# A change to a kernel

A Trainium2 kernel in raw Bass. Each change is traced through the code before it is run; then its result is given, and at the end why.

## The inputs

From the reference program:

~~~python
D_MODEL = 1024
BATCH = 1
SEQ = 256
DEPTH = 1
PLE_DIM = 256
MLA_HEADS = 8
QK_NOPE_DIM = 64
QK_ROPE_DIM = 32
V_HEAD_DIM = 64
Q_LORA_RANK = 384
KV_LORA_RANK = 256
ROPE_THETA = 10000.0
Q_BLOCK = 128
CONV_CHANNELS = 512
CONV_WIDTH = 31
MLA_WIDTH = MLA_HEADS * V_HEAD_DIM
D_MIX = MLA_WIDTH + CONV_CHANNELS
IN_PROJ_DIM = Q_LORA_RANK + KV_LORA_RANK + QK_ROPE_DIM + 2 * CONV_CHANNELS
D_FF = 2816
FFN_CONV_WIDTH = 3
NORM_EPS = 1e-6
DEPTH_2 = 2
CHUNK = 64
N_META = 16
DIFF_HEADS = 4
DIFF_HEAD_DIM = 64
DIFF_V_DIM = 2 * DIFF_HEAD_DIM
FOX_HEADS = 8
FOX_HEAD_DIM = 64
DIFF_QK_W = DIFF_HEADS * 2 * DIFF_HEAD_DIM
DIFF_V_W = DIFF_HEADS * DIFF_V_DIM
FOX_W = FOX_HEADS * FOX_HEAD_DIM
EVEN_IN_W = 2 * DIFF_QK_W + DIFF_V_W + 3 * FOX_W + FOX_HEADS
EVEN_MIX_W = DIFF_V_W + FOX_W
RET_HEADS = 4
RET_QK_DIM = D_MODEL // RET_HEADS
RET_V_DIM = 2 * RET_QK_DIM
RET_QK_W = RET_HEADS * RET_QK_DIM
RET_V_W = RET_HEADS * RET_V_DIM
RET_IN_W = 2 * RET_QK_W + 2 * RET_V_W
def setup_inputs(seed=0):
    out = dict(first_inputs(seed))
    for name, value in second_inputs(seed + 1).items():
        if name != "x":
            out[name + "_2"] = value
    return out
def setup_inputs(seed=0):
    import zlib
    import numpy as np
    out = dict(_drawn_inputs(seed))
    spreads = {}
    factors = {'g_q_a': 4.571,
     'g_kv_a': 3.035,
     'conv_b': 3.192,
     'conv_ln_b': 17.382,
     'ffn_dw_b': 8.0,
     'g_ple': 3.215,
     'diff_lambda_2': 5.55,
     'diff_subln_g_2': 35.53,
     'conv_ln_g': 2.726}
    for name, (base, spread) in spreads.items():
        noise = np.random.default_rng([zlib.crc32(name.encode()), seed]).standard_normal(out[name].shape)
        drawn = base * np.exp(spread * noise) if base else spread * noise
        out[name] = __import__('jax').numpy.asarray(drawn.astype(out[name].dtype))
    for name, factor in factors.items():
        out[name] = (out[name] * factor).astype(out[name].dtype)
    return out
~~~

## The kernel

This version passes the check below. Parts that the changes do not touch are left out, as marked.

~~~python
from contextlib import ExitStack
import numpy as np
import concourse.bass as bass
from concourse import mybir
F32 = mybir.dt.float32
F32R = mybir.dt.float32r
I32 = mybir.dt.int32
ALU = mybir.AluOpType
ACT = mybir.ActivationFunctionType
P = 128
D = 1024
KD = D // P
N1 = 256
# ... lines 14 to 19 left out
CT = CONV_C // P
# ... lines 21 to 71 left out
OUTS = [i for i, (t, d, h, m) in enumerate(UNITS) if not d or m == 1]
ORDER = {i: n for n, i in enumerate(OUTS)}
# ... lines 74 to 127 left out
def build(nc, a, out):
    with ExitStack() as ctx:
# ... lines 130 to 150 left out
        acc1 = sb("acc1", [P, N2])
        acc2 = sb("acc2", [P, N2])
# ... lines 153 to 163 left out
        ones = sb("ones", [P, P])
# ... lines 165 to 215 left out
        cv = m1("cv", [P, CT, N1])
# ... lines 217 to 243 left out
        f0h, f0l = (nc.alloc_sbuf_tensor_at(name, [P, FT2, XS], F32R, offset=f0_at + 4 * n * FT2 * XS)[:, :, 0:N2]
                    for n, name in enumerate(("f0h", "f0l")))
# ... lines 246 to 267 left out
        rsum = (acc1, acc2)
# ... lines 269 to 289 left out
        spread, moments = acc1[:, 0:48].rearrange("p (t n) -> p t n", t=2), acc1[:, 64:68].rearrange("p (t n) -> p t n", t=2)
        log_var, inv_dev = (acc2[:, 2 * n:2 * n + 2] for n in range(2))
# ... lines 292 to 295 left out
        ps_all = ctx.enter_context(nc.psum_tensor("ps", [P, 8, 512], F32))
        ps = [ps_all[:, b, :] for b in range(8)]
# ... lines 298 to 310 left out
        dve_chain, act_chain = sem("dve_chain"), sem("act_chain")
# ... lines 312 to 316 left out
        taps_landed, conv_acc, c_mid = [sem("taps_landed0"), sem("taps_landed1")], sem("conv_acc"), sem("c_mid")
        conv_out, csq_ready, cstat_ready, cvar_ready, cnorm_ready = sem("conv_out"), sem("csq_ready"), sem("cstat_ready"), sem("cvar_ready"), sem("cnorm_ready")
# ... lines 319 to 376 left out
        def _(sp):
# ... lines 378 to 397 left out
            def deep(name, w, depth):
# ... lines 399 to 401 left out
                def turn(i):
                    for u in range(2):
                        for j, kt in enumerate(kts):
# ... lines 405 to 472 left out
            for j, col in enumerate((0, 512, 768)):
# ... lines 474 to 476 left out
            for j, col in enumerate([0, 256, 512, 768, 1024, 1280, 1536, 1792, 2048, 2304, 2560, 2816]):
# ... lines 478 to 486 left out
            deep("ret_out", a["ret_w_out_2"][0], 16)
            loop("ffn_up1", 16, a["ffn_w1_2"][1], KD)
            for j in range(16):
                c, q = C0["ffn_down1"] + j, j % 8
                columns(c, c % 2, a["ffn_w2_2"][1][4 * q * P:(4 * q + 4) * P, :], 4, 512 * (j // 8), 512)
            def store(t, cols):
                sp.dma_start(out[0, P * t:P * t + P, cols], tok[:, t, cols]).then_inc(stored, 16)
            for n, (t, cols) in enumerate(((0, HALF_B), (0, HALF_A), (1, HALF_A), (1, HALF_B))):
                sp.wait_ge(out_ready, n + 1)
                store(t, cols)
            sp.wait_ge(stored, 64)
        @block.gpsimd
        def _(pool):
            nc.gpsimd.memset(ones[:], 1.0).then_inc(set_up, 1)
            nc.gpsimd.memset(ones_row[:], 1.0).then_inc(set_up, 1)
            nc.gpsimd.memset(eps[:, 0:1], EPS1).then_inc(set_up, 1)
            nc.gpsimd.memset(eps[:, 1:2], LN_EPS).then_inc(set_up, 1)
            nc.gpsimd.memset(eps[:, 2:3], 1.0).then_inc(set_up, 1)
            nc.gpsimd.memset(conv_in[:, :, 0:TAPS - 1], 0.0).then_inc(set_up, 1)
            nc.gpsimd.memset(conv_in[:, :, TAPS - 1 + N1:], 0.0).then_inc(set_up, 1)
            nc.gpsimd.memset(cw_rows[:, :, TG - 1, :], 0.0).then_inc(set_up, 1)
            def sums(n, values=None, cols=slice(0, N1), step=1):
                for k in range(0, SUMMED[n], step):
                    pool.wait_ge(sq_ready, KD * n + k + 1)
                    if k == 0:
                        wait(pool, stat_ready, n)
                        if values is not None:
                            nc.gpsimd.tensor_copy(acc1[:, cols], values[:, k, cols])
                        nc.gpsimd.tensor_copy(acc2[:, cols], sq[:, k % 2, cols]).then_inc(acc_ready, 1)
                    else:
                        pool.wait_ge(acc_ready, ACC0[n] + k)
                        if values is not None:
                            nc.gpsimd.tensor_tensor(acc1[:, cols], acc1[:, cols], values[:, k, cols], ALU.add)
                        nc.gpsimd.tensor_tensor(acc2[:, cols], acc2[:, cols], sq[:, k % 2, cols], ALU.add).then_inc(acc_ready, 1)
            sums(S_X)
            pool.dma_start(eye[:], a["c_eye"]).then_inc(const_in, 16)
            pool.dma_start(mask1[:], a["c_mask1"]).then_inc(const_in, 16)
            for m in range(CT):
                pool.wait_ge(g_sig, m + 1)
                nc.gpsimd.tensor_tensor(conv_in[:, m, TAPS - 1:TAPS - 1 + N1], ta[:, m % 2, 0:N1], ra[:, m % 2, 0:N1], ALU.mult)\
                    .then_inc(conv_in_ready, 1)
            pool.wait_ge(conv_in_ready, CT)
            pool.wait_ge(krope_mul, 1)
            nc.gpsimd.tensor_copy(kt_[NOPE:P, :, :], rope_t[NOPE:P, 0, :].unsqueeze(1).broadcast_to([P - NOPE, HEADS, N1])).then_inc(krope_ready, 1)
            pool.wait_ge(krope_ready, 1)
            pool.wait_ge(csq_ready, 2)
            pool.wait_ge(conv_out, 2)
            nc.gpsimd.tensor_tensor(acc1[:, 0:N1], cv[:, 0, :], cv[:, 1, :], ALU.add)
            nc.gpsimd.tensor_tensor(acc2[:, 0:N1], sq6[:, 0, :], sq6[:, 1, :], ALU.add).then_inc(conv_acc, 1)
            pool.wait_ge(csq_ready, 3)
            pool.wait_ge(conv_out, 3)
# ... lines 538 to 547 stand in the diff
            pool.wait_ge(mm_done, CHUNK_END[c - 2])
            pool.wait_ge(w_hi_ready, 2 * c)
            for s in range(2):
                nc.gpsimd.tensor_copy(w_half(whi, c, s), raw_half(raw, c, s)).then_inc(w_hi_ready, 1)
            pool.wait_ge(cnorm_ready, 1)
            for m in range(CT):
                nc.gpsimd.tensor_tensor(cv[:, m, :], cv[:, m, :], mu[:, 0:N1], ALU.subtract).then_inc(c_mid, 1)
            pool.wait_ge(cnorm_ready, 2)
            for m in (2, 3):
                pool.wait_ge(c_mid, CT)
                nc.gpsimd.tensor_tensor(cv[:, m, :], cv[:, m, :], musq[:, 0:N1], ALU.mult).then_inc(c_mid, 1)
            for m in range(CT):
                pool.wait_ge(c_hi, m + 1)
                nc.gpsimd.tensor_tensor(x1l[:, 4 + m, :], sq6[:, m, :], f32(x1h[:, 4 + m, :]), ALU.subtract).then_inc(c_ready, 1)
            pool.dma_start(f_bias[:], a["even_f_bias_2"].rearrange("a b -> b a")).then_inc(gates_in, 16)
            pool.dma_start(wf[:], a["even_w_in_2"][0].rearrange("(k p) n -> p k n", p=P)[:, :, 3072:3080]).then_inc(gates_in, 16)
            sums(S_MIX)
            sums(S_PRE, step=2)
            def gated(i):
                for u in range(2):
                    m = 2 * i + u
                    pool.wait_ge(ge_ready, m + 1)
                    wait(pool, f_ready, m - 1)
                    nc.gpsimd.tensor_tensor(fa[:, u, 0:N1], ra[:, 2 + u, 0:N1], ta[:, u, 0:N1], ALU.mult).then_inc(f_mul, 1)
                    if u == 1 or not is_first(i):
                        gated_low(m - 1, 1 - u)
            def gated_low(m, u):
                pool.wait_ge(f_hi, m + 1)
                nc.gpsimd.tensor_tensor(f1l[:, at(m), :], fa[:, u, 0:N1], f32(f1h[:, at(m), :]), ALU.subtract).then_inc(f_ready, 1)
            repeat(pool, FT // 2, gated)
            gated_low(FT - 1, (FT - 1) % 2)
            sums(S_E)
            sums(S_FFN)
            def alibi_of(hd, done):
                pool.wait_ge(mm_done, done)
                pool.dma_start(alibi[:, hd], a["c_alibi"][:, hd]).then_inc(const_in, 16)
            alibi_of(0, E0["ple_gate"] + 1)
            pool.wait_ge(near_in, 48)
            for t in (0, 2):
                nc.gpsimd.memset(ve[64:P, t, :], 0.0).then_inc(rows_set, 1)
            pool.wait_ge(rows_set, 2)
            nc.gpsimd.tensor_tensor(sel[:, :], ident[:, 0:8], ident[:, 32:40], ALU.add).then_inc(rows_set, 1)
            pool.wait_ge(rows_set, 3)
            for n0 in range(0, N2, P):
                ins = nc.gpsimd.tensor_scalar(fgs[:, n0:min(n0 + P, N2)], ones[:, 0:min(P, N2 - n0)], 0.0, None, ALU.mult)
            ins.then_inc(rows_set, 1)
            alibi_of(1, E0["ple_gate"] + 3)
            alibi_of(2, E0["ple_gate"] + 4)
            pool.wait_ge(h_ready, 2 * KD)
            pool.wait_ge(rows_set, 4)
            nc.gpsimd.memset(e_mem[64:P, 4 * N2:4 * N2 + 6 * P], 0.0).then_inc(rows_set, 1)
# ... lines 599 to 666 left out
            for hd in range(RH):
                for q in range(1, 4):
# ... lines 669 to 671 left out
                    nc.gpsimd.tensor_tensor(rsum[hd % 2][:, LAST], rsum[hd % 2][:, LAST], rsq[:, n % 2, LAST], ALU.add).then_inc(rsum_ready, 1)
# ... lines 673 to 680 left out
            for n, name in enumerate(("ln_g_2", "ln_b_2")):
# ... lines 682 to 684 left out
        def _(act):
# ... lines 686 to 744 left out
            def raw_columns(j):
                for n, name in enumerate(("ln_g_2", "ln_b_2")):
# ... lines 747 to 780 left out
            for j, width in enumerate((QLORA, KVLORA)):
# ... lines 782 to 793 left out
            for m in range(CT):
                if m >= 2:
                    split_rope_at(C0["q"] + m - 2, 3 * 4, QHEAD, 2 * 4)
                act.wait_ge(g_scaled, m + 1)
                wait(act, conv_in_ready, m - 1)
                A(ra[:, m % 2, 0:N1], tb[:, m % 2, 0:N1], ACT.Sigmoid).then_inc(g_sig, 1)
            act.wait_ge(pt_done, 1)
            A(ph[:, :, :], ps[5][:, :].rearrange("p (k n) -> p k n", k=2), ACT.Copy).then_inc(p_hi, 1)
            for j in range(4):
                act.wait_ge(mm_done, E0["q"] + j + 1)
                A(qt[0:NOPE, 2 * j:2 * j + 2, :], both("q", j)[0:NOPE], ACT.Copy).then_inc(q_ready, 1)
                if j == 1:
                    split_heads_at(C0["kv"])
            for j in range(2):
                act.wait_ge(mm_done, E0["kv"] + j + 1)
                for m in range(2):
                    ins = A(kt_[0:NOPE, 4 * j + m:4 * j + 4:2, :], both("kv", j)[NOPE * m:NOPE * m + NOPE], ACT.Copy)
                ins.then_inc(k_ready, 1)
            nc.scalar.preload_act_table_set("natural_log_exp_and_others")
            act.wait_ge(mm_done, E0["kv"] + 3)
            for t in range(2):
                A(v1[:, t, :], ps[2 * ((P0["kv"] + 2) % 2) + t][:, :], ACT.Copy).then_inc(v_ready, 1)
            def conv_square(m):
                act.wait_ge(conv_out, m + 1)
                A(sq6[:, m, :], cv[:, m, :], ACT.Square).then_inc(csq_ready, 1)
            for i in range(LOOP1):
                if T1_LAG <= i < 16 + T1_LAG:
                    u = i - T1_LAG
                    n = UNITS1[u][0] + 1
                    act.wait_ge(t_done, u + 1)
                    wait(act, pv_done, u - 1)
                    A(pt1[:, u % 2, 0:n, :], ps[TURNED[u % 2]][:, 0:n * P].rearrange("p (k n) -> p k n", k=n), ACT.Copy).then_inc(pT_ready, 1)
                if i < 16:
                    w = P * (UNITS1[i][0] + 1)
                    act.wait_ge(max_ready, i + 1)
                    wait(act, t_done, i - 3)
                    A(p1[:, i % 4, 0:w], s1[:, i % 2, 0:w], ACT.Exp, bias=small[:, i, 1:2], scale=-1.0,
                      accum_out=small[:, i, 2:3]).then_inc(p_exp, 1)
                for m in range(CT):
                    if i == taps_done(m):
                        conv_square(m)
                if i in PLE_HI_AT:
                    split_aside(C0["ple"], pw_hi, PLE_HI_AT.index(i))
                if i in MIX_HI_AT:
                    split_at(C0["mix_out"], (MIX_HI_AT.index(i),))
                if i == CSTAT_AT + 1:
                    act.wait_ge(cstat_ready, 1)
                    link(A(mu[:, 0:N1], ps[6][:, 0:N1], ACT.Copy, scale=1.0 / CONV_C))
                    A(musq[:, 0:N1], mu[:, 0:N1], ACT.Square).then_inc(cnorm_ready, 1)
                if i == CSTAT_AT + 3:
# ... lines 844 to 850 stand in the diff
                    first, last, t = O_TILES[n]
                    act.wait_ge(ot1_done, n + 1)
                    A(x1h[:, first:last, P * t:P * t + P], ps[O_BANK[n]][:, P * first:P * last].rearrange("p (k n) -> p k n", n=P), ACT.Copy).then_inc(o_hi, 1)
                if i in (18, 19):
                    pair = ((0, 1), (2, 3))[i - 18]
                    for m in pair:
                        act.wait_ge(cn_ready, m + 1) if m < 2 else act.wait_ge(c_mid, CT + m - 1)
                        A(sq6[:, m, :], cv[:, m, :], ACT.Silu, bias=c2("conv_ln_b", m), scale=c2("conv_ln_g", m)).then_inc(silu_ready, 1)
                    for m in pair:
                        act.wait_ge(silu_ready, m + 1)
                        A(x1h[:, 4 + m, :], sq6[:, m, :], ACT.Copy).then_inc(c_hi, 1)
            nc.scalar.preload_act_table_set("natural_log_exp_and_others")
            act.wait_ge(w_hi_ready, 2 * (C0["mix_out"] + 2))
            def e_out(j):
                act.wait_ge(mm_done, E0["ple"] + j + 1)
                for m in range(2):
                    ins = A(e[:, 2 * j + m, :], ps[e_bank(j) + m][:, 0:N1], ACT.Copy)
                ins.then_inc(e_late, 1)
            for j in range(4):
                if j == 2:
                    split_aside(C0["gate_up"], fw_hi, 0)
                    split_aside(C0["gate_up"], fw_hi, 1)
                elif j < 2:
                    split_at(C0["mix_out"] + j + 2)
                for m in range(2):
                    if j < 3:
                        squares(S_MIX, 2 * j + m, y[:, 2 * j + m, 0:N1])
                    else:
                        squares(S_MIX, 2 * j + m, ps[2 * ((P0["mix_out"] + j) % 2) + m][:, 0:N1], done=E0["mix_out"] + 4)
            split_at(C0["gate_up"] + 1)
            rms(S_MIX)
            e_out(1)
            e_out(2)
            for k in range(KD):
                act.wait_ge(tile_ready, TILES[S_PRE] + k + 1)
                A(x1h[:, k, :], h[:, k, META:], ACT.Copy, scale=c1("g_ffn_pre", k)).then_inc(xh_ready, 1)
                squares(S_PRE, k, h[:, k, META:])
                if k == 0:
                    e_out(3)
                if k in (3, 5):
                    c = C0["gate_up"] + 2
                    split_hi(c % 2, c // 2, CHUNK_END[C0["mix_out"] + 2], (k // 2 - 1,))
            rms(S_PRE)
            nc.scalar.preload_act_table(ACT.Gelu_apprx_tanh)
            def gelu_at(m, u):
                act.wait_ge(taps_ready, m + 1)
                A(ra[:, 2 + u, 0:N1], tb[:, u, 0:N1], ACT.Gelu_apprx_tanh, bias=col2[:, at(3 * FT + m)]).then_inc(ge_ready, 1)
            def gated_high(m, u):
                act.wait_ge(f_mul, m + 1)
                A(f1h[:, at(m), :], fa[:, u, 0:N1], ACT.Copy).then_inc(f_hi, 1)
# ... lines 901 to 1036 left out
            for c in range(8):
                for k, i in enumerate(WITH[c]):
# ... lines 1039 to 1156 left out
        def _(dve):
# ... lines 1158 to 1223 left out
            def angle():
# ... lines 1225 to 1227 left out
                link(V.tensor_scalar(ang[R, 1, :], ang[R, 0, :], turn[R, 1:2], turn[R, 2:3], ALU.mult, ALU.add))
                link(V.tensor_scalar(ang[R, 1, :], ang[R, 1, :], magic, None, ALU.add))
                link(V.tensor_scalar(ang[R, 1, :], ang[R, 1, :], magic, None, ALU.subtract))
            def angle_rest():
                link(V.scalar_tensor_tensor(ang[R, 2, :], ang[R, 1, :], -p_1, ang[R, 0, :], ALU.mult, ALU.add))
                link(V.scalar_tensor_tensor(ang[R, 2, :], ang[R, 1, :], -p_2, ang[R, 2, :], ALU.mult, ALU.add))
                link(V.scalar_tensor_tensor(ang[R, 2, :], ang[R, 1, :], -p_3, ang[R, 2, :], ALU.mult, ALU.add))
                link(V.tensor_scalar(ang[R, 2, :], ang[R, 2, :], turn[R, 3:4], turn[R, 4:5], ALU.add, ALU.min))
                V.tensor_scalar(ang[R, 2, :], ang[R, 2, :], -3.1415925, None, ALU.max).then_inc(ang_ready, 1)
            def columns_out():
# ... lines 1238 to 1241 left out
                for j in range(2):
                    V.tensor_tensor_reduce(var[0:1, 64 * j:64 * j + 64], lam_rows[:, 128 * j:128 * j + 64], lam_rows[:, 128 * j + 64:128 * j + 128],
                                           1.0, 0.0, ALU.mult, ALU.add, lam_s[:, j:j + 1]).then_inc(lam_sum, 1)
# ... lines 1245 to 1288 left out
                query_rope(0)
            conv_input(3, first_rope)
            def tap_columns(m):
                shape = [P, TG * TS, 32]
                V.tensor_tensor(diag[m], eye[:, :].unsqueeze(1).broadcast_to(shape),
                                cw[:, TG * TS * m:TG * TS * (m + 1)].unsqueeze(2).broadcast_to(shape), ALU.mult).then_inc(diag_ready, 1)
            for j in range(1, 4):
                query_rope(j)
                if j == 1:
                    split_heads_at(C0["kv"])
            dve.wait_ge(p_hi, 1)
            V.tensor_tensor(pl[:, :, :], ps[5][:, :].rearrange("p (k n) -> p k n", k=2), f32(ph[:, :, :]), ALU.subtract).then_inc(p_ready, 1)
            link(V.tensor_tensor(rope_t[R, 0, :], qkv[R, 5, :], trig, ALU.mult))
            V.tensor_copy(rope_t[NOPE:QHEAD, 1, :], rope_t[QHEAD:P, 0, :])
            link(V.tensor_copy(rope_t[QHEAD:P, 1, :], rope_t[NOPE:QHEAD, 0, :]))
            V.tensor_tensor(rope_t[R, 0, :], rope_t[R, 0, :], rope_t[R, 1, :], ALU.add).then_inc(krope_mul, 1)
            dve.wait_ge(lam_exp, 1)
            link(V.tensor_tensor(lam_s[:, 5:6], lam_s[:, 2:3], lam_s[:, 3:4], ALU.subtract))
            V.tensor_scalar(lam_s[:, 4:5], lam_s[:, 5:6], LAM_INIT, None, ALU.add).then_inc(lam_one, 1)
            dve.wait_ge(const_in, 32)
            for m in range(CT):
                tap_columns(m)
            def conv_evac(m):
                dve.wait_ge(conv_pe, m + 1)
                V.tensor_scalar(cv[:, m, :], ps[7 - m % 2][:, 0:N1], c2("conv_b", m), None, ALU.add).then_inc(conv_out, 1)
            for i in range(LOOP1):
                if i < 16:
                    w = P * (UNITS1[i][0] + 1)
                    dve.wait_ge(s_done, i + 1)
                    wait(dve, p_exp, i - 1)
                    V.tensor_tensor_reduce(s1[:, i % 2, 0:w], ps[SCORES[i % 2]][:, 0:w], mask1[:, N1 - w:N1], -SC1, 3.0e38,
                                           ALU.add, ALU.min, small[:, i, 1:2]).then_inc(max_ready, 1)
                for m in range(CT):
                    if i == taps_done(m):
                        conv_evac(m)
                if 1 <= i < 17:
                    u = i - 1
                    dve.wait_ge(p_exp, u + 1)
                    V.reciprocal(small[:, u, 3:4], small[:, u, 2:3]).then_inc(p_sum, 1)
                if N1_LAG <= i < 16 + N1_LAG:
                    u = i - N1_LAG
                    t, hd = UNITS1[u]
                    dve.wait_ge(pv_done, u + 1)
                    dve.wait_ge(p_sum, u + 1)
                    V.tensor_scalar(o_tok[:, t, VDIM * hd:VDIM * hd + VDIM], ps[2 + u % 2][:, 0:VDIM], small[:, u, 3:4], None,
                                    ALU.mult).then_inc(o_norm, 1)
                if i in PLE_LO_AT:
                    split_aside(C0["ple"], pw_hi, pw_lo, (PLE_LO_AT.index(i),))
                if i in MIX_LO_AT:
                    n = MIX_LO_AT.index(i)
# ... lines 1339 to 1344 stand in the diff
                    m = (i - CSTAT_AT - 4) // 2
                    dve.wait_ge(c_mid, m + 1)
                    V.tensor_tensor(cv[:, m, :], cv[:, m, :], musq[:, 0:N1], ALU.mult).then_inc(cn_ready, 1)
                if i == FIRST_E_AT[-1] + 1:
                    dve.wait_ge(e_first, 1)
                    V.tensor_copy(e[:, 0:2, :], ps[6][:, :].rearrange("p (k n) -> p k n", k=2)).then_inc(e_copied, 1)
                if i in LO1_AT:
                    n = LO1_AT.index(i)
                    first, last, t = O_TILES[n]
                    dve.wait_ge(o_hi, n + 1)
                    lo, hi = (x[:, first:last, P * t:P * t + P] for x in (x1l, x1h))
                    V.tensor_tensor(lo, ps[O_BANK[n]][:, P * first:P * last].rearrange("p (k n) -> p k n", n=P), f32(hi), ALU.subtract).then_inc(o_ready, 1)
            split_at(C0["mix_out"] + 1, (1,))
            def post_norm(n, gain, done, signal, posts, between=None):
                base, gain_in, x0 = done
                dve.wait_ge(rstd_ready, n + 1)
                for k in range(KD + 1):
                    if between is not None:
                        between(k)
                    if k < KD:
                        if k >= 2:
                            dve.wait_ge(signal, base + k - 1)
                        V.scalar_tensor_tensor(ta[:, k % 2, 0:N1], y[:, k, 0:N1], c1(gain, k), rstd[:, n % 3, 0:N1],
                                               ALU.mult, ALU.mult).then_inc(post_ready, 1)
                    if k >= 1:
                        x_low(x0, k - 1, h[:, k - 1, META:], gain_in and c1(gain_in, k - 1))
                    if k < KD:
                        dve.wait_ge(post_ready, posts + k + 1)
                        V.tensor_tensor(h[:, k, META:], h[:, k, META:], ta[:, k % 2, 0:N1], ALU.add).then_inc(signal, 1)
            for j in range(4):
                dve.wait_ge(mm_done, E0["mix_out"] + j + 1)
                for m in range(2):
                    if j == 3:
                        dve.wait_ge(sq_ready, KD * S_MIX + 2 * j + m + 1)
                    V.tensor_copy(y[:, 2 * j + m, 0:N1], ps[2 * ((P0["mix_out"] + j) % 2) + m][:, 0:N1]).then_inc(tile_ready, 1)
                if j == 1:
                    dve.wait_ge(lam_done, 1)
                    link(V.tensor_scalar(neg_lam[:, :], ps[4][:, 0:1], -1.0, None, ALU.mult))
                if j < 3:
                    split_at(C0["mix_out"] + j + 2)
            V.memset(gt[:, :, 0:2], 0.0)
            split_at(C0["gate_up"] + 1, (0,))
            split_at(C0["gate_up"] + 1, (1,))
            post_norm(S_MIX, "g_mix_post", (TILES[S_PRE], "g_ffn_pre", X_FFN), tile_ready, 0)
            split_at(C0["gate_up"] + 2)
            r_pre = rstd[:, S_PRE % 3, 0:N1]
            dve.wait_ge(rstd_ready, S_PRE + 1)
            def gate_up(i):
                for u in range(2):
                    m = 2 * i + u
# ... lines 1395 to 1404 left out
                    V.scalar_tensor_tensor(fa[:, 2 + u, 0:N1], gt[:, u, 1:1 + N1], col2[:, at(FT + m)], ra[:, u, 0:N1],
                                           ALU.mult, ALU.add).then_inc(t1_ready, 1)
                    dve.wait_ge(t1_ready, m + 1)
                    V.scalar_tensor_tensor(tb[:, u, 0:N1], gt[:, u, 2:2 + N1], col2[:, at(2 * FT + m)], fa[:, 2 + u, 0:N1],
                                           ALU.mult, ALU.add).then_inc(taps_ready, 1)
# ... lines 1410 to 1438 left out
            def residual(n, name, per, j, x0, cols):
                def columns(i):
                    if i > 0:
                        return
                    if j < 3:
                        dve.wait_ge(gb_hi, j + 1)
                        for c, gain in enumerate(("ln_g_2", "ln_b_2")):
# ... lines 1446 to 1449 left out
                def put(k, bank):
                    V.scalar_tensor_tensor(y[:, k, cols], h[:, k, cols], ALPHA, bank[:, 0:size(cols)], ALU.mult, ALU.add).then_inc(tile_ready, 1)
# ... lines 1452 to 1458 left out
            for j in range(4):
                for k in (2 * j, 2 * j + 1):
# ... lines 1461 to 1463 left out
                    V.tensor_tensor(h[:, k, META:], h[:, k, META:], ta[:, k % 2, 0:N1], ALU.add).then_inc(h_ready, 1)
# ... lines 1465 to 1486 left out
            V.tensor_scalar(fg[:, 0, :], ps[7][0:8, 0:N2], f_bias[:, 0:1], None, ALU.add).then_inc(fz_ready, 1)
            def forget_gates(i):
                if i == GATES + 1:
                    dve.wait_ge(fl_ready, 1)
                    link(V.scalar_tensor_tensor(fg[:, 1, :], fg[:, 0, :], 0.0, fg[:, 3, :], ALU.min, ALU.subtract))
                    link(V.tensor_tensor_scan(fg[:, 2, :], ones_row[:, :], fg[:, 1, :], 0.0, ALU.mult, ALU.add))
# ... lines 1493 to 1497 left out
            def even_unit(i):
                forget_gates(i)
                diff_norm(i - NORM)
                if i < len(UNITS):
# ... lines 1502 to 1506 left out
                    V.tensor_tensor_reduce(s2[0:n, i % 2, 0:w], ps[score_bank(i)][0:n, 0:w], mask, -SC2, 3.0e38,
                                           ALU.add, ALU.min, small[0:n, i, 1:2]).then_inc(u_max, 1)
                if 1 <= i <= len(UNITS):
# ... lines 1510 to 1515 left out
                    if diff and m == 1:
                        link(V.tensor_tensor(inv, inv, neg_lam[0:n, :], ALU.mult))
                        dve.wait_ge(u_alone, ORDER[u] + 1)
                        V.scalar_tensor_tensor(pu, pu, inv, p2[(u - 1) % P2][0:n, 0:w], ALU.mult, ALU.add).then_inc(u_pn, 1)
# ... lines 1520 to 1537 left out
            def even_value_tiles(c):
                v = VALUE_CHUNKS.index(c)
                dve.wait_ge(even_v_turned, v + 1)
                for t, (q0, n) in enumerate(TOK):
                    V.tensor_copy(ve[0:n, t, 256 * v:256 * v + 256], ps[2 * (c % 2) + t // 2][0:n, 256 * (t % 2):256 * (t % 2) + 256]).then_inc(ve_ready, 1)
            for c in range(8):
                for k, i in enumerate(WITH[c]):
# ... lines 1545 to 1563 left out
            def layer_apply(n, j, k, cols):
                V.tensor_tensor(y[:, at(k), cols], y[:, at(k), cols], mu[:, cols], ALU.add).then_inc(sub_ready, 1)
                dve.wait_ge(sub_ready, KD * j + k + 1)
                V.tensor_tensor(y[:, at(k), cols], y[:, at(k), cols], rstd[:, n % 3, cols], ALU.mult).then_inc(norm_ready, 1)
            def raw_tiles(event, bank, slot, n, done, used, cols):
# ... lines 1569 to 1571 left out
                for m in range(2):
                    V.scalar_tensor_tensor(ta[:, m, cols], mu[:, cols], ps[bank + m][:, w:w + 1], ps[bank + m][:, 0:w], ALU.mult, ALU.add).then_inc(raw_sub, 1)
# ... lines 1574 to 1669 left out
            def token_rows(t, cols):
                half = cols.start // 512
                b, c0 = 2 * ((P0["ffn_down1"] + half) % 2) + t, cols.start % 512
                return V.scalar_tensor_tensor(tok[:, t, cols], tok[:, t, cols], ALPHA, ps[b][:, c0:c0 + size(cols)], ALU.mult, ALU.add)
# ... lines 1674 to 1677 left out
            def scaled(t, cols):
                V.scalar_tensor_tensor(tok[:, t, cols], tok[:, t, cols], inv_dev[:, t:t + 1], gains[:, 1, cols], ALU.mult, ALU.add).then_inc(out_ready, 1)
# ... lines 1680 to 1707 left out
            link(V.tensor_tensor(tok[:, 1, B_LAST], tok[:, 1, B_LAST], ps[4][:, 0:256], ALU.add))
# ... lines 1709 to 1716 left out
        def _(pe):
            T = nc.tensor
            rows_x, rows_q, rows_o, rows_e, rows_r, rows_f = (xh, xl), (qxh, qxl), (xoh, xol), (xeh, xel), (xrh, xrl), (f0h, f0l)
            rows_x1, rows_f1, rows_g1 = (x1h, x1l), (f1h, f1l), (g1h, g1l)
            def three(dst, w, x, first, last):
                T.matmul(dst, w[0], x[0], start=first, stop=False)
                T.matmul(dst, w[0], x[1], start=False, stop=False)
                return T.matmul(dst, w[1], x[0], start=False, stop=last)
# ... lines 1725 to 1727 left out
            def product(c, slot, outs, x, at_x, cols, kt=KD, k0=0, first=True, last=True, ready=None, order=None, half_at=None, beside=None):
                order = order or range(kt)
                halves = 0
                for n, k in enumerate(order):
# ... lines 1732 to 1761 left out
            def outputs_deep(name, n, at_x, x, depth, ready, behind=None):
                kts = [min(8, depth - 8 * j) for j in range((depth + 7) // 8)]
                for i in range(0, 2):
                    for u in range(2):
                        pe.wait_ge(tile_ready, TILES[n] + 4 * i + 2 * u - 2)
                        for q, kt in enumerate(kts):
# ... lines 1768 to 1772 left out
            def stat(n, cols=None):
# ... lines 1774 to 1776 left out
                sums = [(ps[5], acc1, lambda k: y[:, k, cols])] if cols is not None else []
                sums.append((ps[4], acc2, lambda k: sq[:, k % 2, at_x]))
                for bank, total, _ in sums:
                    ins = T.matmul(bank[:, 0:size(at_x)], ones[:, :], total[:, at_x], start=True, stop=not rest)
                for k in rest:
                    pe.wait_ge(sq_ready, KD * n + k + 1)
                    for bank, _, tiles in sums:
                        ins = T.matmul(bank[:, 0:size(at_x)], ones[:, :], tiles(k), start=False, stop=k == KD - 1)
                ins.then_inc(stat_ready, 1)
            TOK1 = slice(0, N1)
            def warm(n, bank=3):
                for _ in range(n):
                    T.matmul(ps[bank][:, 0:P], ones[:, :], ones[:, :], start=True, stop=True)
# ... lines 1790 to 1792 left out
            T.transpose(ps[0][:, 0:KD], g_rows[:, :], ident[0:KD, 0:KD]).then_inc(cols_t, 1)
            for k in range(KD):
# ... lines 1795 to 1797 left out
                for t in range(2):
                    ins = T.transpose(ps[4 + k % 4][:, P * t:P * t + P], xt[:, t, P * k:P * k + P], ident[:, :])
# ... lines 1800 to 1802 left out
            def others():
                pe.wait_ge(small_in, 16 * (len(ROWS2) + len(ROWS1) + 6))
                T.transpose(ps[7][:, 0:R2N], rows2[:, :], ident[0:R2N, 0:R2N])
                T.transpose(ps[7][:, 2 * P:2 * P + R1N], rows1[:, :], ident[0:R1N, 0:R1N])
                for m in range(CT):
                    for g in range(TG):
                        at0 = P + TS * (TG * m + g)
                        ins = T.transpose(ps[7][:, at0:at0 + TS], cw_rows[:, TG * m + g, :, :].rearrange("i j c -> i (j c)"), ident[0:TS, 0:TS])
                ins.then_inc(cols_t, 1)
                for k in range(KD):
                    ins = T.transpose(ps[5][:, META * k:META * k + META], meta_rows[:, P * k:P * k + P], ident[0:META, 0:META])
                ins.then_inc(meta_done, 1)
            def late_rows():
                pe.wait_ge(pos_in, 48)
                pe.wait_ge(meta_ready, 1)
                for kt in range(2):
                    for t in range(2):
                        ins = T.transpose(ps[5][:, N1 * kt + P * t:N1 * kt + P * t + P], pt[:, t, P * kt:P * kt + P], ident[:, :])
# ... lines 1821 to 1837 left out
            for m in range(CT):
                pe.wait_ge(qkv_ready, 4 + 2 * m) if m < 2 else pe.wait_ge(g_scaled, m - 1)
                product(C0["conv_in"] + m, (C0["conv_in"] + m) % 2, pair("conv_in", m, N1), rows_x1, TOK1, 256).then_inc(mm_done, 1)
                if m == 0:
                    pe.wait_ge(cols_ready, 3)
                    for t in range(5):
                        j, n = (0, t) if t < 3 else (1, t - 3)
                        pe.wait_ge(sq6_ready, t + 1)
                        ins = T.matmul(ps[6 + j][:, 0:N1], ones[:, :], sq6[:, t, :], start=n == 0, stop=n == (2, 1)[j])
# ... lines 1847 to 1858 left out
            def conv_taps(first, last):
                for n in range(first, min(CT * TS, last)):
# ... lines 1861 to 1866 left out
                    for g in range(TG):
                        ins = T.matmul(ps[7 - m % 2][32 * g:32 * g + 32, 0:N1], diag[m][:, TS * g + i, :], taps_in[:, m, g, TG * i:TG * i + N1],
# ... lines 1869 to 1880 left out
                        ins = three(dst, tile(c, D * k + 2 * P * j + col, P), [v[:, 3 + k, TOK1] for v in rows_q], k == 0, k == 1)
                ins.then_inc(mm_done, 1)
            pe.wait_ge(k_ready, 1)
            b = 2 * ((P0["kv"] + 2) % 2)
            for t in range(2):
                for k in range(2):
                    wv = tile(c, D * k + HEADS * NOPE, HEADS * VDIM)
                    xv = [v[:, 3 + k, P * t:P * t + P] for v in rows_q]
                    ins = three(ps[b + t][:, :], xv, wv, k == 0, k == 1)
            ins.then_inc(mm_done, 1)
            pe.wait_ge(lrstd_ready, 2)
            conv_taps(0, TAPS_BEFORE)
            pe.wait_ge(k_ready, 2)
            pe.wait_ge(krope_ready, 1)
            pe.wait_ge(q_ready, 4)
            pe.wait_ge(qrope_ready, 4)
            def scores(i):
                t, hd = UNITS1[i]
                wait(pe, max_ready, i - 1)
                T.matmul(ps[SCORES[i % 2]][:, 0:P * (t + 1)], qt[:, hd, P * t:P * t + P], kt_[:, hd, 0:P * (t + 1)],
                         start=True, stop=True).then_inc(s_done, 1)
            def mixed(k):
                pe.wait_ge(o_ready, 2 + k // 2) if k < 4 else pe.wait_ge(c_ready, k - 3)
            def mix(j, *tiles, first=False, last=False):
                c = C0["mix_out"] + j
                return product(c, c % 2, pair("mix_out", j, N1), rows_x1, TOK1, 256, kt=len(tiles), order=tiles, first=first, last=last, ready=mixed)
            pe.wait_ge(p_ready, 1)
            def e_product(j, dst, m, ks=(0, 1)):
                w0 = N1 * j + P * m
                for k in ks:
                    ins = three(dst, (pw_hi[:, D * k + w0:D * k + w0 + P], pw_lo[:, D * k + w0:D * k + w0 + P]), (ph[:, k, :], pl[:, k, :]), k == 0, k == 1)
                return ins
            scores(0)
            for i in range(LOOP1):
                if i + 1 < 16:
                    scores(i + 1)
                if T1_LAG <= i < 16 + T1_LAG:
                    u = i - T1_LAG
                    pe.wait_ge(p_exp, u + 1)
                    pe.wait_ge(v_ready, 2)
                    wait(pe, pT_ready, u - 1)
                    for b in range(UNITS1[u][0] + 1):
                        ins = T.transpose(ps[TURNED[u % 2]][:, P * b:P * b + P], p1[:, u % 4, P * b:P * b + P], ident[:, :])
                    ins.then_inc(t_done, 1)
                if V1_LAG <= i < 16 + V1_LAG:
                    u = i - V1_LAG
                    t, hd = UNITS1[u]
                    pe.wait_ge(pT_ready, u + 1)
                    wait(pe, o_norm, u - 1)
                    for b in range(t + 1):
                        ins = T.matmul(ps[2 + u % 2][:, 0:VDIM], pt1[:, u % 2, b, :], v1[:, b, VDIM * hd:VDIM * hd + VDIM],
# ... lines 1932 to 1941 stand in the diff
                    n = FIRST_E_AT.index(i)
                    if n == 0:
                        pe.wait_ge(cvar_ready, 1)
                        pe.wait_ge(w_lo_ready, 2 * (C0["ple"] + 1))
                    ins = e_product(0, ps[6][:, N1 * (n // 2):N1 * (n // 2) + N1], n // 2, (n % 2,))
                    if n == 3:
                        ins.then_inc(e_first, 1)
                if i == 18:
                    pe.wait_ge(max_ready, 16)
                    mix(0, 0, 1, first=True)
                if i in TURN1_AT:
                    n = TURN1_AT.index(i)
                    first, last, t = O_TILES[n]
                    pe.wait_ge(o_norm, O_NEED[n])
                    pe.wait_ge(conv_out, CT)
                    wait(pe, o_ready, n)
                    for k in range(first, last):
                        ins = T.transpose(ps[O_BANK[n]][:, P * k:P * k + P], o_tok[:, t, P * k:P * k + P], ident[:, :])
                    ins.then_inc(ot1_done, 1)
            mix(1, 0, 1, first=True)
            mix(0, 2, 3)
            mix(1, 2, 3)
            mix(0, 4, 5, 6, 7, last=True).then_inc(mm_done, 1)
            mix(1, 4, 5, 6, 7, last=True).then_inc(mm_done, 1)
            pe.wait_ge(meta_ready, 1)
            pe.wait_ge(lam_one, 1)
            pe.wait_ge(pT_ready, 16)
            T.matmul(ps[4][:, 0:1], ones[0:1, :], lam_s[:, 4:5], start=True, stop=True).then_inc(lam_done, 1)
            c = C0["mix_out"]
            for j in (2, 3):
                pe.wait_ge(tile_ready, TILES[S_MIX] + 2 * j - 2)
                product(c + j, (c + j) % 2, pair("mix_out", j, N1), rows_x1, TOK1, 256).then_inc(mm_done, 1)
            pe.wait_ge(e_copied, 1)
            for j in range(1, 4):
                pe.wait_ge(tile_ready, TILES[S_MIX] + 4 + 2 * j) if j < 3 else pe.wait_ge(o_ready, 3)
                for m in range(2):
                    ins = e_product(j, ps[e_bank(j) + m][:, 0:N1], m)
                ins.then_inc(mm_done, 2 if j == 1 else 1)
                if j == 1:
                    stat(S_MIX)
            def slot_tile(c):
                return lambda at0: tile(c, at0, P)
            def two_chunks(name, weights, ready, free, beside=None):
                c = C0[name]
                def step(u, k):
                    if name == "ple_gate" and u == 1:
                        pe.wait_ge(gate_lo, 1)
                    elif k % 4 == 0:
                        pe.wait_ge(w_lo_ready, 2 * (c + u) + 1 + k // 4)
                    for dst, col, _ in pair(name, u, N1):
                        ins = three(dst, weights[u](256 * k + col), [v[:, k, TOK1] for v in rows_x1], k == 0, k == KD - 1)
# ... lines 1993 to 2004 left out
            def pre_stat(k):
# ... lines 2006 to 2009 left out
                T.matmul(ps[4][:, 0:N1], ones[:, :], sq[:, k % 2, TOK1], start=k == 1, stop=False).then_inc(acc_ready, 1)
                if k == KD - 1:
                    T.matmul(ps[4][:, 0:N1], ones[:, :], acc2[:, TOK1], start=False, stop=True).then_inc(stat_ready, 1)
# ... lines 2013 to 2024 left out
            for j in range(4):
                pe.wait_ge(gv_scaled, FT - 1 + j) if j < 2 else pe.wait_ge(tile_ready, TILES[S_FFN] + 2 * j - 2)
                for q, kt in enumerate(kts):
# ... lines 2028 to 2047 left out
            for k in range(KD):
                ins = T.matmul(ps[7][0:8, 0:N2], wf[:, k, :], h[:, k, :], start=k == 0, stop=k == KD - 1)
            ins.then_inc(fb_done, 1)
            def scores(i):
# ... lines 2052 to 2065 left out
                T.matmul(s, qs[:, unit, q0:q0 + n], ks[:, unit, 0:w], start=True, stop=False)
                ins = T.matmul(s, ql(unit)[:, q0:q0 + n], ks[:, unit, 0:w], start=False, stop=diff)
                if not diff:
                    ins = T.matmul(s, sel[:, hd:hd + 1].broadcast_to([P, n]), fgs[:, 0:w], start=False, stop=True)
                ins.then_inc(u_s_done, 1)
            def even_unit(i):
# ... lines 2072 to 2078 left out
                if i >= T_LAG and i - T_LAG in ORDER:
# ... lines 2080 to 2085 left out
                    for b in range(t + 1):
                        k0, kn = TOK[b]
                        ins = T.transpose(ps[6 + o % 2][0:kn, P * b:P * b + rows], p2[(i - T_LAG) % P2][0:rows, k0:k0 + kn], ident[0:rows, 0:rows])
                    ins.then_inc(u_t_done, 1)
                if i >= V_LAG and i - V_LAG in ORDER:
# ... lines 2091 to 2100 left out
                    for b in range(t + 1):
                        ins = T.matmul(dst, ve[:, b, v0:v0 + P], pt2[o % PT2][:, b, 0:nq], start=b == 0, stop=b == t)
                    ins.then_inc(u_pv, 1)
                hd = i - NORM - 1
                if 0 <= hd < 4:
# ... lines 2106 to 2109 left out
                    T.matmul(ps[1][:, 0:N2], ones[:, :], oasq[:, hd, :], start=True, stop=True).then_inc(oastat, 1)
            def even_value_turn(c):
                v = VALUE_CHUNKS.index(c)
                pe.wait_ge(even_v_out, 2 * v + 2)
                for m in range(2):
                    for t, (q0, n) in enumerate(TOK):
                        ins = T.transpose(ps[2 * (c % 2) + t // 2][0:n, 256 * (t % 2) + P * m:256 * (t % 2) + P * m + P], tb[:, m, q0:q0 + n], ident[:, :])
# ... lines 2117 to 2121 left out
            for c in range(8):
# ... lines 2123 to 2125 left out
                for n, ins in enumerate(qkv_products(chunk, chunk % 2, 2 * (c % 2), rows_e)):
                    if n + 1 == steps:
                        ins.then_inc(mm_done, 1)
                    for k, i in enumerate(WITH[c]):
# ... lines 2130 to 2159 left out
            def value_turn(j, u):
                pe.wait_ge(vt_ready, 2 * j + 2)
                wait(pe, rv_ready, 3 * (j - 1) + 1)
                for m in range(2):
                    for t, (q0, n, _) in enumerate(KEYS):
                        ins = T.transpose(ps[4 + 2 * u + t // 2][0:n, 256 * (t % 2) + P * m:256 * (t % 2) + P * m + P],
# ... lines 2166 to 2184 left out
            def ret_scores(hd):
                for st in range(3):
# ... lines 2187 to 2189 left out
                    for kt in range(2):
                        ins = T.matmul(ps[4 + u % 2][0:sn, tq:N2], rqk[:, hd, 2 + kt, t0:t0 + sn], rqk[:, hd, kt, tq:N2], start=kt == 0, stop=kt == 1)
                    ins.then_inc(rs_done, 1)
            def ret_stat(hd):
                pe.wait_ge(rsum_ready, 3 * hd + 3)
                wait(pe, r_rstd_ready, hd - 1)
                T.matmul(ps[RSTAT[hd]][:, 0:N1], ones[:, :], rsum[hd % 2][:, LAST], start=True, stop=True).then_inc(rstat, 1)
            ret_scores(0)
            value_turn(7, 1)
            for hd in range(RH):
# ... lines 2200 to 2204 left out
                for q in range(4):
                    n = 4 * hd + q
                    wait(pe, ro_ready, n - 1)
                    for st in range(3):
                        _, sn, t0 = KEYS[st]
                        ins = T.matmul(ps[6 + n % 2][:, t0 - META:N1], rv[:, st, RV * hd + P * q:RV * hd + P * q + P], rs[:, hd % 2, st, t0:N2],
# ... lines 2211 to 2221 left out
            def h_turn():
                pe.wait_ge(hn_ready, 3 * KD)
                for t in range(2):
                    for k in range(KD):
                        ins = T.transpose(ps[4 + 2 * t + k // 4][:, P * (k % 4):P * (k % 4) + P], h[:, k, META + P * t:META + P * t + P], ident[:, :])
                ins.then_inc(h_turned, 1)
            def last_down(j, k, tokens, c0=0, cols=512, apart=None):
                kt, half = 4 * (j % 8) + k, j // 8
                w = tile(C0["ffn_down1"] + j, 512 * k + c0, cols)
                for t in tokens:
# ... lines 2232 to 2235 left out
                    T.matmul(dst, f1h[:, kt, at_t], w[0], start=first, stop=False)
                    T.matmul(dst, f1l[:, kt, at_t], w[0], start=False, stop=False)
                    ins = T.matmul(dst, f1h[:, kt, at_t], w[1], start=False, stop=kt == FT2 - 1)
# ... lines 2239 to 2267 left out
def constants():
# ... lines 2269 to 2275 left out
    for t, (q0, n) in enumerate(TOK):
# ... lines 2277 to 2282 left out
    for t, (k0, n, first) in enumerate(KEYS):
# ... lines 2284 to 2308 left out
~~~

## The check

Each version is built for the chip and then run in the instruction-level simulator with its race detector on. The run must end, and the outputs must be finite and agree with the reference within bounds. A version can fail by a data race, a semaphore race, a deadlock, NaN or inf, wrong values, a read of memory that it has not written, or a refusal by the build. The simulator fills memory that was never written with NaN and refuses most reads of bytes that still belong to an earlier tile. The race detector takes semaphore waits and drains, with what follows from them, as order. Queue order serves between TensorE's matmuls and transposes, except in the row-tile case below; on another engine it does not order a compute instruction's write after an earlier compute instruction's read, whatever the distance. It also counts as data races, when nothing orders them, two engines on one PSUM bank and 32-partition quadrant, reads included; two matmuls from different row tiles of one tiling mode into one bank and quadrant; and two Pool instructions in which different Q7 cores both read or both write the same 16 partitions, the cores being counted from each operand's start partition. A wait on an engine's compute instruction covers its earlier compute instructions. Most reads of SBUF or PSUM bytes last written under another tensor's name are refused, padding included.

## Change 1, to the kernel above

~~~diff
--- before.py
+++ after.py
@@ -538,10 +538,10 @@
             pool.wait_ge(conv_acc, 1)
             nc.gpsimd.tensor_tensor(acc1[:, 0:N1], acc1[:, 0:N1], cv[:, 2, :], ALU.add)
             nc.gpsimd.tensor_tensor(acc2[:, 0:N1], acc2[:, 0:N1], sq6[:, 2, :], ALU.add).then_inc(conv_acc, 1)
-            pool.wait_ge(csq_ready, 4)
             pool.wait_ge(conv_out, 4)
             pool.wait_ge(conv_acc, 2)
-            nc.gpsimd.tensor_tensor(acc1[:, 0:N1], acc1[:, 0:N1], cv[:, 3, :], ALU.add)
+            nc.gpsimd.tensor_tensor(acc1[:, 0:N1], acc1[:, 0:N1], cv[:, 3, :], ALU.add).then_inc(conv_acc, 1)
+            pool.wait_ge(csq_ready, 4)
             nc.gpsimd.tensor_tensor(acc2[:, 0:N1], acc2[:, 0:N1], sq6[:, 3, :], ALU.add).then_inc(conv_acc, 1)
             c = C0["mix_out"] + 1
             pool.wait_ge(raw_landed[c % 2], 32 * (c // 2 + 1))
@@ -844,7 +844,7 @@
                     act.wait_ge(cvar_ready, 1)
                     link(A(lnv[:, 0:N1], var[:, 0:N1], ACT.Ln, bias=eps[:, 0:1]))
                     A(musq[:, 0:N1], lnv[:, 0:N1], ACT.Exp, scale=-0.5).then_inc(cnorm_ready, 1)
-                if i == 16:
+                if i == 17:
                     nc.scalar.preload_act_table(ACT.Silu)
                 if i in HI1_AT:
                     n = HI1_AT.index(i)
@@ -1339,6 +1339,7 @@
                     split_at(C0["mix_out"] + n // 2, (n % 2,))
                 if i == CSTAT_AT + 2:
                     dve.wait_ge(cnorm_ready, 1)
+                    dve.wait_ge(cstat_ready, 2)
                     V.scalar_tensor_tensor(var[:, 0:N1], ps[6][:, N1:2 * N1], 1.0 / CONV_C, musq[:, 0:N1], ALU.mult, ALU.subtract).then_inc(cvar_ready, 1)
                 if i in (CSTAT_AT + 4, CSTAT_AT + 6):
                     dve.wait_ge(cnorm_ready, 2)
@@ -1932,10 +1933,9 @@
                                        start=b == 0, stop=b == t)
                     ins.then_inc(pv_done, 1)
                 if i == CSTAT_AT + 1:
-                    pe.wait_ge(conv_acc, 3)
-                    for n0, x in ((0, acc1), (N1, acc2)):
-                        ins = T.matmul(ps[6][:, n0:n0 + N1], ones[:, :], x[:, 0:N1], start=True, stop=True)
-                    ins.then_inc(cstat_ready, 1)
+                    for n, x in enumerate((acc1, acc2)):
+                        pe.wait_ge(conv_acc, 3 + n)
+                        T.matmul(ps[6][:, N1 * n:N1 * n + N1], ones[:, :], x[:, 0:N1], start=True, stop=True).then_inc(cstat_ready, 1)
                 if i % 2 == 0:
                     conv_taps(TAPS_BEFORE + TAPS_BESIDE * i, TAPS_BEFORE + TAPS_BESIDE * (i + 2))
                 if i in FIRST_E_AT:
~~~

### Trace

1. The hunks in order.
 - Pool, line 538: the wait `csq_ready, 4` moves below the acc1 add of tile 3. That add now increments `conv_acc` itself, so its final count becomes 4. Buffers: `acc1`, `acc2`, `cv`, `sq6`.
 - ACT, line 844: the Silu table preload moves from i == 16 to i == 17.
 - DVE, line 1339: `dve.wait_ge(cstat_ready, 2)` is added before the read of `ps[6][:, N1:2 * N1]`.
 - PE, line 1932: the two statistic matmuls into bank 6 now wait `conv_acc` 3 and 4 separately, and each increments `cstat_ready`, so its count goes from 1 to 2.

2. Pool counts. The first pair gives `conv_acc` 1 and the second gives 2; then `pool.wait_ge(conv_acc, 2)`, the acc1 add gives 3 and the acc2 add gives 4. Does the earlier acc1 add lose an order? It reads `cv[:, 3, :]`, covered by `pool.wait_ge(conv_out, 4)`, and acc1 from the second pair, covered by wait 2. It does not read `sq6`. The acc2 add reads `sq6[:, 3, :]` after `csq_ready, 4`, and its old acc2 is covered by wait 2. The two adds touch separate tensors, with every operand starting at partition 0, so each Q7 core stays on its own partitions. All operands are SBUF, legal for Pool. Closed.

3. Can the increments to 3 and 4 be confused by a waiter? Both come from Pool in program order, and the second is also gated by `csq_ready, 4`. The first matmul, waiting 3, reads only acc1; the second, waiting 4, reads only acc2. The count 3 therefore stands for the acc1 add, and 4 covers both. Closed. `cstat_ready` is likewise incremented only by two TensorE matmuls, which complete in program order per the Trainium skill's TensorE page.

4. Deadlock? PE at i = CSTAT_AT + 1 waits 4, which needs `csq_ready` 4, from ACT's `conv_square(3)` at i == taps_done(3). Before the change, PE's wait for 3 already needed `csq_ready` 4 through Pool, so the need is the same as before. DVE's wait for 2 follows a wait on `cnorm_ready`, which comes from ACT after `cstat_ready` 1. Neither PE's second matmul nor Pool's last add waits on DVE's `cvar_ready`. No new cycle.

5. ACT preload. The Exp with `p1` runs while i < 16, and the Ln and Exp of the variance run at CSTAT_AT + 3. Silu runs at i in (18, 19), after the preload at 17. `CSTAT_AT` is in the left-out lines, but a later preload cannot come before a Ln that the earlier one followed; Copy is filler in every set. Closed.

6. PSUM bank 6. The PE sequence is now: wait 3, matmul to `ps[6][:, 0:256]`, `cstat_ready` = 1; wait 4, matmul to `ps[6][:, 256:512]`, `cstat_ready` = 2. The ACT reader is unchanged: `act.wait_ge(cstat_ready, 1)` then `A(mu[:, 0:N1], ps[6][:, 0:N1], ACT.Copy, scale=1.0 / CONV_C)`. N1 = 256 and F32, so both halves share one 2 KiB bank, 512 columns. The matmul with `ones` [P, P] writes all 128 partitions, thus all four quadrants, and ACT reads all four.

7. Does something order ACT's read against the second matmul? Read after matmul: ACT waits only for 1, which the first matmul meets; it has no wait for 2. Matmul after read: the second matmul waits for `conv_acc` 4, from Pool's acc2 add, which needs `csq_ready` 4, the `conv_square(3)` on ACT. Pool does not wait on the mu copy there: its `cnorm_ready, 1` wait stands after the adds. So neither direction is ordered. The columns are disjoint, but the Trainium skill's PSUM page says that two engines on one bank and quadrant collide even at disjoint columns, and it calls for guarding by bank. The old code incremented `cstat_ready` only after the second matmul, and that closed this pair. The finding stands: a PSUM bank conflict.

8. The DVE read. It waits `cstat_ready` 2, so it follows both matmuls, and `cnorm_ready` 1 from the Square after the mu copy, so it follows ACT's read too. Each matmul has start=True and stop=True, and clearing the bits leaves the first half's data intact. Later e products in bank 6 wait `cvar_ready, 1` at n == 0. Closed.

9. Weighing. Counts, tables, accumulation bits and Pool sums hold. The single fault is ACT's copy of bank 6 after `cstat_ready` 1 beside TensorE's second matmul into the same bank and quadrants, with no order on any schedule. The race detector counts such a pair whatever the columns. Forecast: a data race on PSUM bank 6.

Verdict before the run: it fails with a data race (chance of passing: 4 in 100).

### Result

The version failed with a data race.

~~~text
PsumBankConflict: PSUM bank conflict (core 0): Activation READ(ps) and the earlier PE WRITE(ps) both use PSUM bank 6, partitions 0-31, and nothing orders them: the earlier instruction is PE instruction #692 and engine Activation is only synchronized with PE instructions through #691.
Prior Instruction I-7376 :  PE Matmult wait:S[conv_acc]>=4 out=[dt.float32@ps_set+3328:[[4096, 128], [1, 256]]] in=[dt.float32@acc2_set:[[272, 128], [1, 256]], dt.float32@ones_set:[[128, 128], [1, 128]]] start_tensor_calc=True stop_tensor_calc=True tile_size=(128, 128) tile_position=(0, 0)  update:S[cstat_ready]++1
Current Instruction I-1817 : ACT Activation wait:S[cstat_ready]>=1 out=[dt.float32@mu_set:[[272, 128], [1, 256]]] in=[dt.float32@ps_set+3072:[[4096, 128], [1, 256]], 0, 0.001953125, 0] func=ActivationFunctionType.Copy  update:S[act_chain]++1
~~~

## Trying a fix

Step 7 found this fault. The prior instruction, PE #692, is the second statistic matmul, waiting `conv_acc` >= 4 and writing `ps` from 3328; ACT's Copy into `mu` reads from 3072 after `cstat_ready` >= 1, which reaches only #691. ACT must wait for 2 before reading bank 6, partitions 0-31 included.

~~~diff
--- before.py
+++ after.py
@@ -838,5 +838,5 @@
                     split_at(C0["mix_out"], (MIX_HI_AT.index(i),))
                 if i == CSTAT_AT + 1:
-                    act.wait_ge(cstat_ready, 1)
+                    act.wait_ge(cstat_ready, 2)
                     link(A(mu[:, 0:N1], ps[6][:, 0:N1], ACT.Copy, scale=1.0 / CONV_C))
                     A(musq[:, 0:N1], mu[:, 0:N1], ACT.Square).then_inc(cnorm_ready, 1)
~~~

Count 2 comes only after both matmuls, so ACT's copy follows every statistic write to bank 6, and DVE's read still follows that copy through `cnorm_ready`. The split Pool adds and the early first matmul remain. Neither matmul waits for the copy, and the original single increment imposed the same dependence on both sums, so no new cycle appears. The moved Silu preload is the small remaining risk, since some table users stand in left-out lines. Chance of passing: 95 in 100.

The patched version passed the check.

The run confirms that with ACT's wait at 2 the bank 6 pair is ordered and no deadlock or second fault shows; the patched version was not run on a chip. The patch cures the fault. It gives up a `mu` copy that starts after the first matmul alone. DVE's wait for 2 stays but is now implied by `cnorm_ready` 1. The Pool split and the preload at 17 passed, though neither was tested alone.

## Why change 1 failed

The rule that decides the case is that two engines on one PSUM bank and quadrant need an order even at disjoint columns. The check states it, and so does the PSUM page of the Trainium skill. Before the change one increment, after the second matmul, made count 1 cover both.

A chip is exposed too: the PSUM page reports an error and mostly wrong data for a TensorE write meeting a ScalarE read, when the accesses overlap in time (not run here).

The trace in hindsight. Step 7 decided it and holds: ACT's wait for 1 is met by the first matmul, and the second matmul's wait for `conv_acc` 4 leads back, on ACT, no further than `conv_square(3)`, not to the `mu` copy.

Step 4 leaves the place of `conv_square(3)` to `taps_done`, which is left out; it rightly rests on the same need in the kernel before the change. Step 5 does without the value of `CSTAT_AT`. The patched version keeps the Pool split, both `conv_acc` waits, the `cstat_ready` count of 2 with DVE's wait for it, and the later Silu preload, so its pass supports steps 2 to 4 and 8 in the simulator. The trace named no second fault.

To carry over. When one completion signal for several matmuls into one PSUM bank is split into one per matmul, check that each reader on another engine is ordered against every write into that bank and quadrant, even when its own columns are already finished.
